# A change to a kernel

A Trainium2 kernel in raw Bass. Each change is traced through the code before it is run; then its result is given, and at the end why.

## The inputs

From the reference program:

~~~python
D_MODEL = 1024
BATCH = 1
SEQ = 256
DEPTH = 2
DEC_BATCH = 8
DEC_SEQ = 1
PAST_LEN = 2048
PAGE_SIZE = 128
MIX_WIDTH = D_MODEL
HG_WIDTH = 3 * D_MODEL // 8
HG_DK = 64
HG_DV = 64
HG_HEADS = HG_WIDTH // HG_DV
RET_WIDTH = 3 * D_MODEL // 8
RET_DV = 64
RET_HEADS = RET_WIDTH // RET_DV
RET_DK = RET_DV // 2
RET_QK = RET_HEADS * RET_DK
S5_WIDTH = MIX_WIDTH - HG_WIDTH - RET_WIDTH
S5_GROUP = 16
S5_GROUPS = S5_WIDTH // S5_GROUP
S5_STATE = 64
D_FF = 4 * D_MODEL
IN_WIDTH = 4 * HG_WIDTH + 2 * RET_QK + 2 * RET_WIDTH + S5_WIDTH
CHUNK = 16
ROPE_BASE = 10000.0
EPS = 1e-5
ALPHA = (2.0 * DEPTH) ** 0.25
BETA = (8.0 * DEPTH) ** -0.25
kernel_name = "hymba_hgrn2_retnet_s5_deepnorm_step"
~~~

The reference program's inputs, by name, type and shape:

~~~text
x_prompt: float32 [1, 256, 1024]
x_sample: float32 [8, 1, 1024]
state_hgrn: float32 [2, 8, 6, 64, 64]
state_ret: float32 [2, 8, 6, 32, 64]
state_s5_re: float32 [2, 8, 16, 64]
state_s5_im: float32 [2, 8, 16, 64]
w_in: float32 [2, 1024, 2944]
hgrn_lb_logits: float32 [2, 384]
hgrn_norm_w: float32 [2, 64]
ret_norm_w: float32 [2, 384]
s5_log_dt: float32 [2, 16]
s5_a_re: float32 [2, 16, 64]
s5_a_im: float32 [2, 16, 64]
s5_b_re: float32 [2, 16, 64, 16]
s5_b_im: float32 [2, 16, 64, 16]
s5_c_re: float32 [2, 16, 16, 64]
s5_c_im: float32 [2, 16, 16, 64]
s5_d: float32 [2, 256]
s5_glu_w: float32 [2, 256, 256]
s5_glu_b: float32 [2, 256]
w_out: float32 [2, 1024, 1024]
ln1_w: float32 [2, 1024]
ln1_b: float32 [2, 1024]
w_up: float32 [2, 1024, 4096]
w_down: float32 [2, 4096, 1024]
ln2_w: float32 [2, 1024]
ln2_b: float32 [2, 1024]
~~~

## The kernel

This version passes the check below. Parts that the changes do not touch are left out, as marked.

~~~python
from contextlib import ExitStack
import numpy as np
import concourse.bass as bass
from concourse import mybir
ALU = mybir.AluOpType
ACT = mybir.ActivationFunctionType
F32 = mybir.dt.float32
F32R = mybir.dt.float32r
U8 = mybir.dt.uint8
DEPTH = 2
D_MODEL = 1024
SEQ = 256
NSAMP = 8
PAST_LEN = 2048
T = SEQ + NSAMP
KT = D_MODEL // 128
# ... lines 17 to 21 left out
FF_TILES = 32
# ... lines 23 to 30 left out
SU, HF, HQ, HI, RQ, RK, RV, HGT, RG = 0, 2, 5, 8, 11, 13, 15, 18, 21
# ... lines 32 to 35 left out
UP_B = DOWN_A + 2 * KT
DOWN_B = UP_B + FF_TILES // 2
N_CHUNKS = DOWN_B + 2 * KT
# ... lines 39 to 53 left out
PV = {}
_at = 0
for _name, _n in (("log_dt", 8), ("a_re", 8), ("a_im", 8), ("d", 2), ("glu_b", 2), ("hg_norm", 1), ("ret_norm", 3),
                  ("ln1_w", 8), ("ln1_b", 8), ("ln2_w", 8), ("ln2_b", 8), ("logits", 3)):
# ... lines 58 to 62 left out
for _name, _n in (("ident", 128), ("head_mean", 128), ("model_mean", 128), ("cos", T), ("sin", T),
                  ("decay", HEADS * 256), ("k_decay", 512), ("gamma", 2), ("eps", 1), ("pair_sum", 2), ("quad_sum", 4), ("steps", S5_CHUNKS)):
# ... lines 65 to 69 left out
def _plan(step, *names, layers=range(DEPTH)):
    for layer in layers:
        PLAN[layer][step] += names
# ... lines 73 to 89 left out
for _l in range(DEPTH):
# ... lines 91 to 101 left out
    _plan((18, 10)[_l], ("glu", 0), ("glu", 1), layers=(_l,))
    _plan(15 + _s, ("hg_far", 0), ("hg_far", 1), layers=(_l,))
    _plan(16, ("tr_rk", 0), ("tr_rk", 1), ("ret_score", 0), ("ret_score", 1), layers=(_l,))
    _plan(16 + _s, ("tr_hkd", 0), ("tr_hkd", 1), layers=(_l,))
    _plan(17, ("ret_score", 2), ("ret_score", 3), layers=(_l,))
    _plan(18, ("tr_rv_sample",), ("tr_rk_sample",), ("tr_rv", 0), ("tr_rv", 1), ("ret_score", 4), ("ret_score", 5), layers=(_l,))
    _plan(17 + _s, ("hg_o_sample",), ("hg_o", 0), ("hg_o", 1), ("hg_o", 2), ("hg_state",), layers=(_l,))
    _plan(19 + _s, ("hg_ms",), layers=(_l,))
    if _l:
        _plan(21, ("hg_rs", 0), ("hg_rs", 1), ("hg_rs", 2), layers=(_l,))
_plan(20, ("ret_kv", 0), ("ret_kv", 1), ("ret_o", 0), ("ret_o", 1), ("ret_o", 2), ("ret_state",))
_plan(21, ("ret_o_sample",))
# ... lines 114 to 121 stand in the diff
_plan(OUT0 + 7, ("ln1_mu", 3), ("ln1_sq", 3))
BEHIND_SEVEN = 4
_plan(UP_A, *[(_n, _k) for _k in range(4, KT) for _n in ("ln1_mu", "ln1_sq")])
# ... lines 125 to 133 stand in the diff
BY_ROW_TILE = ("hg_level", "hg_far", "ret_score")
UNITS_DONE = {}
for _at in UNIT_ORDER:
# ... lines 137 to 142 stand in the diff
          y_out, hg_p_out, rt_p_out, s5_p_out, hg_s_out, rt_s_out, s5_s_out):
    with ExitStack() as ctx:
        def sb(name, shape, dt=F32):
            return ctx.enter_context(nc.sbuf_tensor(name, shape, dt))
        def sem(name):
            return ctx.enter_context(nc.semaphore(name))
# ... lines 149 to 151 left out
        a_high = sb("a_high", [128, KT, T], F32R)
        a_low = sb("a_low", [128, KT, T], F32R)
        X1 = sb("X1", [128, KT, T])
# ... lines 155 to 175 left out
        with ExitStack() as residual_stream:
            X = residual_stream.enter_context(nc.sbuf_tensor("X", [128, KT, T], F32))
            with ExitStack() as mixers:
                def msb(name, shape, dt=F32):
                    return mixers.enter_context(nc.sbuf_tensor(name, shape, dt))
# ... lines 181 to 189 left out
        with ExitStack() as mlp:
            def fsb(name, shape, dt=F32):
                return mlp.enter_context(nc.sbuf_tensor(name, shape, dt))
# ... lines 193 to 228 left out
        sq0 = flat(KT * T, KT * T + T)
        sq_r = flat(KT * T + T, KT * T + 2 * T)
        ln1_shift, ln1_d, ln1_rs = (late[:, 4874 + T * i:4874 + T * i + T] for i in range(3))
        pre_high = [pre_a[:, k, :] for k in range(KT)]
        pre_low = [pre_a[:, KT, :], pre_a[:, KT + 1, :]] + [pre_x[:, WIDE * i:WIDE * i + WIDE] for i in range(KT - 2)]
        sq = flat(0, KT * T).rearrange("p (a b) -> p a b", a=KT)
        def cv(name):
            a, n = CV[name]
            return consts[:, a:a + n]
        def pv(l, name):
            a, n = PV[name]
            return vecs[:, l, a:a + n]
# ... lines 241 to 265 left out
        unit_done = sem("unit_done")
# ... lines 267 to 289 left out
        rsd_ready = sem("rsd_ready")
        hrs_ready = sem("hrs_ready")
        rrs_ready = sem("rrs_ready")
# ... lines 293 to 299 stand in the diff
        xsq_ready = sem("xsq_ready")
        columns_ready = sem("columns_ready")
        prehigh_ready = sem("prehigh_ready")
# ... lines 303 to 306 left out
        sums_ready = sem("sums_ready")
        linear_ready = sem("linear_ready")
        linear_relu = sem("linear_relu")
# ... lines 310 to 316 stand in the diff
        stp_ready = sem("stp_ready")
        dve_step = sem("dve_step")
        par_ready = sem("par_ready")
# ... lines 320 to 340 left out
        gelarg_ready = sem("gelarg_ready")
        gelu_done = sem("gelu_done")
        glu_done = sem("glu_done")
# ... lines 344 to 353 stand in the diff
        s5fin_ready = sem("s5fin_ready")
        cleared = sem("cleared")
        outs = {n: sem("stored_" + n) for n in ("y", "hg_p", "rt_p", "s5_p", "hg_s", "rt_s", "s5_s")}
# ... lines 357 to 359 left out
        def wait_unit(eng, l, name):
# ... lines 361 to 363 left out
            elif name[0] == "hg_far":
# ... lines 365 to 367 left out
            else:
                eng.wait_ge(unit_done, UNITS_DONE[l, name])
        def bank(l, name):
            return mix_bank[unit_index(l, name) % MIX_BANKS]
# ... lines 372 to 378 left out
        def dense_tile(eng, l, c):
            eng.wait_ge(chunk_done, l * N_CHUNKS + c + 1)
# ... lines 381 to 384 left out
        def _(sp):
            sp.dma_start(vecs[:, :, :], vectors).then_inc(vecs_loaded, 16)
            for n in range(DEPTH * N_CHUNKS):
                if n == 2:
                    sp.wait_ge(x_loaded[3], 16)
# ... lines 390 to 398 stand in the diff
                pool.dma_start(S_hg[:, :, :, :], state_hg[l]).then_inc(states_loaded, 16)
                pool.dma_start(S_rt[:, :, :, :], state_rt[l]).then_inc(states_loaded, 16)
            def own_block(l, i):
# ... lines 402 to 406 left out
                elif i == 5:
                    wait_unit(pool, l, ("tr_hkd", 1))
                elif l:
                    wait_unit(pool, l - 1, ("ret_kv", 1))
                src = vs_tok[:, i // 3, 128 * (i % 3):128 * (i % 3) + 128]
# ... lines 412 to 427 left out
            for l in range(DEPTH):
# ... lines 429 to 431 left out
                else:
                    pool.wait_ge(chunk_done, l * N_CHUNKS)
                    pool.memset(level_space, 0.0).then_inc(cleared, 1)
                for k in range(N_IN):
                    if k > 2:
                        pool.wait_ge(chunk_done, l * N_CHUNKS + k - 2)
# ... lines 438 to 444 left out
                    if k == (21, 18)[l]:
                        pool.wait_ge(shg_ready, 3 * l + 3)
                        pool.dma_start(hg_s_out[l], S_hg[:, :, :, :]).then_inc(outs["hg_s"], 16)
                        pool.wait_ge(s5fin_ready, 2 * l + 2)
                        pool.dma_start(s5_p_out[l], s5fin[:, :, :]).then_inc(outs["s5_p"], 16)
                        pool.dma_start(s5_s_out[l], s5xs[:, :, :, :]).then_inc(outs["s5_s"], 16)
                pool.wait_ge(srt_ready, 2 * l + 2)
                pool.dma_start(rt_s_out[l], S_rt[:, :, :, :]).then_inc(outs["rt_s"], 16)
# ... lines 453 to 458 stand in the diff
                    pool.dma_start(mats[:, :], matrices[l + 1]).then_inc(mats_loaded, 16)
                    pool.wait_ge(outs["hg_s"], 16 * (l + 1))
                    pool.wait_ge(outs["rt_s"], 16 * (l + 1))
# ... lines 462 to 467 stand in the diff
        def _(pe):
            def unit(l, name):
                g = unit_index(l, name)
                need(pe, unit_free[g % MIX_BANKS], g // MIX_BANKS)
                return mix_bank[g % MIX_BANKS]
            def s5_tab_in(l, u):
# ... lines 474 to 476 left out
                b = unit(l, u)
# ... lines 478 to 480 left out
                mm.then_inc(unit_done, 1)
            def s5_tab_near(l, u):
# ... lines 483 to 492 left out
                mm.then_inc(unit_done, 1)
            def s5_sel(l, u):
# ... lines 495 to 500 left out
                mm.then_inc(unit_done, 1)
            def s5_in(l, u):
# ... lines 503 to 511 left out
                mm.then_inc(unit_done, 1)
            def s5_in_sample(l, u):
# ... lines 514 to 520 left out
                mm.then_inc(unit_done, 1)
            def s5_out(l, u):
# ... lines 523 to 537 left out
            def s5_out_sample(l, u):
# ... lines 539 to 545 left out
                mm.then_inc(unit_done, 1)
            def transposes(l, u, src, rows, cols):
# ... lines 548 to 550 left out
                mm.then_inc(unit_done, 1)
# ... lines 552 to 596 left out
            def hg_level(l, u):
# ... lines 598 to 604 left out
                for f in range(3):
                    for t in range(2):
                        for i in range(4 if r < PACKED_LEVELS else 2 if r == 5 else 1):
                            to = BLOCK * i if r < PACKED_LEVELS else 64 * i
# ... lines 609 to 636 left out
            def hg_kv(l, u):
# ... lines 638 to 644 left out
                mm.then_inc(unit_done, 1)
            def ret_kv(l, u):
# ... lines 647 to 649 left out
                for h in range(4 * i, min(4 * i + 4, HEADS)):
# ... lines 651 to 654 left out
                    if h in (3, 5):
                        mm.then_inc(unit_done, 1)
            def hg_o(l, u):
# ... lines 658 to 670 left out
                mm.then_inc(unit_done, 1)
            def hg_o_sample(l, u):
# ... lines 673 to 678 left out
                mm.then_inc(unit_done, 1)
            def ret_o_sample(l, u):
# ... lines 681 to 686 left out
                mm.then_inc(unit_done, 1)
# ... lines 688 to 699 left out
            def ret_state(l, u):
# ... lines 701 to 709 left out
                mm.then_inc(unit_done, 1)
            def ret_o(l, u):
# ... lines 712 to 722 left out
                mm.then_inc(unit_done, 1)
            def glu(l, u):
# ... lines 725 to 728 left out
                mm.then_inc(unit_done, 1)
            def head_mean(l, u, src):
                b = unit(l, u)
                pe.matmul(b[:, 0:T], cv("head_mean"), src, start=True, stop=True).then_inc(unit_done, 1)
            def head_power(l, u, w):
# ... lines 734 to 737 left out
                mm.then_inc(unit_done, 1)
            def head_spread(l, u, w):
# ... lines 740 to 745 left out
                mm.then_inc(unit_done, 1)
# ... lines 747 to 749 left out
            def hg_rs(l, u):
# ... lines 751 to 755 left out
            def ret_var(l, u):
                pe.wait_ge(rsq_ready, 3 * l + 3)
                head_power(l, u, 1)
# ... lines 759 to 776 stand in the diff
                pe.wait_ge(ready, n)
                mm = pe.matmul(b[:, 0:T], cv("model_mean"), src[:, k, :], start=(k == first), stop=(k == last))
                if k == last:
                    mm.then_inc(unit_done, 1)
            def ln1_shift_(l, u):
                partial_mean(l, u, xraw_ready, 4 * l + u[1] + 1, X1, 0, 1)
            def ln1_mu(l, u):
# ... lines 784 to 798 stand in the diff
                bnk = stream_bank[g % STREAM_BANKS]
                first = c < DOWN_A or (UP_B <= c < DOWN_B) or (c - DOWN_A) % 2 == 0
                last = c < DOWN_A or (UP_B <= c < DOWN_B) or (c - DOWN_A) % 2 == 1
# ... lines 802 to 805 left out
                down = DOWN_A <= c < UP_B or c >= DOWN_B
                width = WIDE if UP_A <= c < DOWN_A else T
                for kk in kks:
                    if down:
                        k = kk + (0 if first else 8)
                        xh, xl = h_high[:, k, :], h_low[:, k, :]
                        if c in (DOWN_A, DOWN_A + 1, DOWN_B, DOWN_B + 1):
                            pe.wait_ge(h_ready, 32 * l + (FF_HALF if c >= DOWN_B else 0) + k + 1)
# ... lines 814 to 818 left out
                    else:
                        k = MIX_ORDER[kk] if OUT0 <= c < UP_A else kk
                        xh, xl = a_high[:, k, :], a_low[:, k, :]
                        if c in (0, OUT0, UP_B):
                            pe.wait_ge(a_ready, 24 * l + 8 * (0, OUT0, UP_B).index(c) + kk + 1)
# ... lines 824 to 855 left out
        def _(act):
            def tile(l, c):
                return dense_tile(act, l, c)
            def got(l, name):
                wait_unit(act, l, name)
                return bank(l, name), unit_freed(l, name)
            def copied(s, n, freed):
                act.wait_ge(s, n)
                act.sem_inc(freed, 1)
            def split_high(n):
# ... lines 866 to 870 left out
                act.activation(w_high[:, n % SPLIT_SLOTS, :], w_raw[:, n % RAW_SLOTS, :], ACT.Copy).then_inc(high_ready, 1)
            def s5_dt(l):
                act.activation(par[:, 0, :], pv(l, "log_dt"), ACT.Exp).then_inc(act_params, 1)
# ... lines 874 to 879 left out
            def table_copies(l, lx, part):
                if part == 0:
                    for t in range(4):
                        b, fu = got(l, ("s5_tab_in", lx, t))
                        act.activation(tab_in[:, 2 * t:2 * t + 2, :, :], b[:, :].rearrange("p (j r n) -> p j r n", j=2, r=2), ACT.Copy).then_inc(tab_ready, 1)
                        copied(tab_ready, 12 * lx + t + 1, fu)
                else:
                    for h in range(2):
                        b, fu = got(l, ("s5_tab_near", lx, h))
                        bv = b[:, :].rearrange("p (j n) -> p j n", j=4)
                        for i in range(S5_STEP):
                            rows = slice(32 * i, 32 * i + 32)
                            act.activation(s5_near[rows, 4 * h:4 * h + 4, 32 * i:128], bv[rows, :, 32 * i:128], ACT.Copy).then_inc(tab_ready, 1)
                        copied(tab_ready, 12 * lx + 4 * h + 8, fu)
            def near_top(l, r):
                n = 32 if r == 5 else 64
                for h in range(2):
                    b, fu = got(l, ("hg_level", r, h))
                    bv = b[:, 0:6 * n].rearrange("p (f t c) -> p f t c", f=HG_FT, t=2)
                    for at in (0, 64) if r == 5 else (0,):
                        act.activation(near[at:at + n, h, :, :, at + n:at + 2 * n], bv[at:at + n, :, :, :], ACT.Copy).then_inc(near_top_ready, 1)
                    copied(near_top_ready, 10 * l + (2 * h + 2 if r == 5 else 9 + h), fu)
            def near_unpack(l):
                act.wait_ge(near_ready, 10 * l + 10)
                for i in range(4):
                    rows = slice(BLOCK * i, BLOCK * i + BLOCK)
                    act.activation(near[rows, :, :, :, BLOCK * i:BLOCK * i + BLOCK],
                                   near_packed[rows, :, :, :].rearrange("p h (f t) c -> p h f t c", t=2), ACT.Copy).then_inc(near_top_ready, 1)
            def gate_sigmoid(l, i):
                p, _ = tile(l, HGT + i)
                act.activation(gates[:, i, :], p, ACT.Sigmoid).then_inc(gsig_ready, 1)
            def mixer_work(l, c):
                if HF < c <= HF + 3:
# ... lines 913 to 916 left out
                    act.activation(sig_n[:, i, :], p, ACT.Sigmoid, scale=-1.0).then_inc(sig_ready, 1)
# ... lines 918 to 987 left out
                if c == (19, 11)[l]:
                    for m in range(2):
                        b, fu = got(l, ("glu", m))
                        act.activation(gel[:, m, :], b[:, 0:T], ACT.Sigmoid, bias=pv(l, "glu_b")[:, m:m + 1]).then_inc(gel_ready, 1)
                        copied(gel_ready, 3 * l + m + 2, fu)
                if c == 16 + s:
                    for h in range(2):
                        b, fu = got(l, ("hg_far", h))
                        act.activation(far[:, h, :, :], b[:, 0:384].rearrange("p (a b) -> p a b", a=3), ACT.Copy).then_inc(far_ready, 1)
                        copied(far_ready, 2 * l + h + 1, fu)
                if c == 17 + s:
                    for t in range(2):
                        b, fu = got(l, ("tr_hkd", t))
                        act.activation(kt_hg[:, t, :], b[:, 0:384], ACT.Copy).then_inc(kt_ready, 1)
                        copied(kt_ready, 2 * l + t + 1, fu)
                if c == 18 + s:
                    b, fu = got(l, ("hg_o_sample",))
                    pv_ = b[:, 0:24].rearrange("p (f b h) -> p f b h", f=3, b=4)
                    for h in range(2):
                        for bb in range(2):
                            dst = MIX[64 * h:64 * h + 64, 0:3, SEQ:T].rearrange("p f (b c) -> p f b c", c=2)[:, :, :, bb]
                            act.activation(dst, pv_[64 * bb:64 * bb + 64, :, :, h], ACT.Copy).then_inc(ohg_copied, 1)
                    copied(ohg_copied, 7 * l + 4, fu)
                    for ft in range(3):
                        b, fu = got(l, ("hg_o", ft))
                        act.activation(MIX[:, ft, 0:SEQ], b[:, 0:SEQ], ACT.Copy).then_inc(ohg_copied, 1)
                        copied(ohg_copied, 7 * l + 4 + ft + 1, fu)
                        act.activation(head_sq[:, ft, :], MIX[:, ft, :], ACT.Square).then_inc(hsq_ready, 1)
                    b, fu = got(l, ("hg_state",))
                    if l:
                        act.wait_ge(outs["hg_p"], 16 * l)
                        act.wait_ge(outs["rt_p"], 16 * l)
                    act.activation(st_p[:, 0:3, :], b[:, 0:192].rearrange("p (a b) -> p a b", a=3), ACT.Copy).then_inc(stp_ready, 1)
                    copied(stp_ready, 3 * l + 1, fu)
                if c == 19:
                    b, fu = got(l, ("tr_rv_sample",))
                    act.activation(vs_tok[:, 1, :], b[0:NSAMP, 0:384], ACT.Copy).then_inc(vs_ready, 1)
                    copied(vs_ready, 2 * l + 2, fu)
                    b, fu = got(l, ("tr_rk_sample",))
                    act.activation(kr_tok, b[0:NSAMP, 0:256], ACT.Copy).then_inc(ks_ready, 1)
                    copied(ks_ready, 2 * l + 2, fu)
                    for t in range(2):
                        b, fu = got(l, ("tr_rv", t))
                        act.activation(V_tok[:, t, 1, :], b[:, 0:384], ACT.Copy).then_inc(vtok_ready, 1)
# ... lines 1032 to 1034 left out
                if c == 21:
                    for ft in range(3):
                        b, fu = got(l, ("ret_o", ft))
                        act.activation(MIX[:, 3 + ft, 0:SEQ], b[:, 0:SEQ], ACT.Copy).then_inc(ort_copied, 1)
                        copied(ort_copied, 11 * l + ft + 1, fu)
                    b, fu = got(l, ("ret_state",))
                    act.activation(st_p[:, 3, :], b[:, 0:64], ACT.Copy).then_inc(stp_ready, 1)
                    act.activation(st_p[0:64, 4, :], b[0:64, 64:128], ACT.Copy).then_inc(stp_ready, 1)
                    copied(stp_ready, 3 * l + 3, fu)
                if c == 22:
                    b, fu = got(l, ("ret_o_sample",))
                    pq = b[:, 0:32].rearrange("p (i b h) -> p i b h", i=2, b=4)
                    for hp in range(2):
                        for bb in range(2):
                            dst = MIX[64 * hp:64 * hp + 64, 3:6, SEQ:T].rearrange("p f (b c) -> p f b c", c=2)[:, :, :, bb]
                            src = pq[64 * bb:64 * bb + 64, :, :, :]
                            act.activation(dst[:, 0:2, :], src[:, 0, :, hp::2].rearrange("p b h -> p h b"), ACT.Copy).then_inc(ort_copied, 1)
                            act.activation(dst[:, 2, :], src[:, 1, :, hp], ACT.Copy).then_inc(ort_copied, 1)
                    copied(ort_copied, 11 * l + 11, fu)
                if c == 23:
                    for ft in range(3):
                        act.wait_ge(orc_ready, 3 * l + ft + 1)
                        act.activation(head_sq[:, 3 + ft, :], MIX[:, 3 + ft, :], ACT.Square).then_inc(rsq_ready, 1)
            def head_root(l, name, w, ready):
                b, fu = got(l, name)
                act.activation(head_sd[:, w, 0:2, :], b[:, 0:12].rearrange("p (t h) -> p t h", t=2), ACT.Sqrt, scale=1.0 / 64, bias=cv("eps")).then_inc(ready, 1)
                act.activation(head_sd[0:NSAMP, w, 2, :], b[0:NSAMP, 12:18], ACT.Sqrt, scale=1.0 / 64, bias=cv("eps")[0:NSAMP]).then_inc(ready, 1)
                copied(ready, 2 * l + 2, fu)
            def split_a(l, m, ready, n):
                act.wait_ge(ready, n)
                act.activation(a_high[:, m, :], MIX[:, m, :], ACT.Copy).then_inc(ahigh_ready, 1)
            def mixer_end(l):
                act.wait_ge(chunk_done, l * N_CHUNKS + N_IN)
# ... lines 1068 to 1075 left out
            def ln1_columns(l):
                at, _ = PV["ln1_w"]
                act.activation(pre_a[:, 0:KT, T:WIDE].rearrange("p k j -> p j k"), vecs[:, l, at:at + 2 * KT].rearrange("p (j k) -> p j k", j=2), ACT.Copy).then_inc(columns_ready, 1)
            def ln1_scaled(l, m):
                act.wait_ge(xc_ready, 8 * l + m + 1)
                act.activation(pre_high[m][:, 0:T], X1[:, m, :], ACT.Copy, scale=pv(l, "ln1_w")[:, m:m + 1]).then_inc(prehigh_ready, 1)
            def ln1_square(l, m):
                act.activation(sq[:, m, :], X1[:, m, :], ACT.Square).then_inc(xsq_ready, 1)
            def ln1_mean(l):
                b, fu = got(l, ("ln1_mu",))
                act.activation(ln1_d, b[:, 0:T], ACT.Copy).then_inc(mean_ready, 1)
                act.activation(sq0, b[:, 0:T], ACT.Square).then_inc(mean_ready, 1)
                copied(mean_ready, 2 * l + 2, fu)
            def ln1_deviation(l):
                act.wait_ge(var_ready, l + 1)
                act.activation(sq0, sq_r, ACT.Sqrt, bias=cv("eps")).then_inc(deviation_ready, 1)
            def ln1_step(l, c):
                if c == OUT0 + 4:
                    b, fu = got(l, ("ln1_shift",))
                    act.activation(ln1_shift, b[:, 0:T], ACT.Copy, scale=float(KT / 2)).then_inc(shift_ready, 1)
# ... lines 1096 to 1103 left out
                if c == UP_A:
                    ln1_mean(l)
            def ln1_output(l, m):
                act.wait_ge(xn_ready, 8 * l + m + 1)
# ... lines 1108 to 1128 stand in the diff
                act.activation(row_sums[:, m % 2, :], stream_bank[g % STREAM_BANKS][:, T:WIDE], ACT.Copy).then_inc(sums_ready, 1)
            def linear_hidden(l, m):
                n = 16 * l + m
                act.wait_ge(linear_ready, n + 1)
                act.activation(relu[:, m % 2, :], relu[:, m % 2, :], ACT.Relu, scale=-1.0, bias=row_sums[:, m % 2, 1:2]).then_inc(linear_relu, 1)
# ... lines 1134 to 1136 left out
                act.activation(h_full[:, m % 2, :], relu[:, m % 2, :], ACT.Square).then_inc(linear_full, 1)
                act.wait_ge(linear_full, n + 1)
                act.activation(h_high[:, m, :], h_full[:, m % 2, :], ACT.Copy).then_inc(hhigh_ready, 1)
            def hidden(l, m):
# ... lines 1141 to 1148 left out
                act.activation(h_high[:, m % FF_HALF, :], h_full[:, m % 2, :], ACT.Copy).then_inc(hhigh_ready, 1)
            for m in range(0, KT, 2):
                act.dma_start(X[:, m:m + 2, :], xT[:, m:m + 2, :]).then_inc(x_loaded[m // 2], 16)
# ... lines 1152 to 1157 left out
            for m in range(KT):
                if m % 2 == 0:
                    act.wait_ge(x_loaded[m // 2], 16)
                act.activation(a_high[:, m, :], X[:, m, :], ACT.Copy).then_inc(ahigh_ready, 1)
            split_high(1)
            for l in range(DEPTH):
                for c in range(N_CHUNKS):
# ... lines 1165 to 1170 stand in the diff
                            mixer_end(l)
                    elif c <= UP_A:
                        ln1_step(l, c)
                    elif c <= DOWN_A:
# ... lines 1175 to 1187 left out
                    elif c < UP_B:
                        if c == DOWN_A + 1:
                            ln1_output(l, 0)
                        elif (c - DOWN_A) % 2 == 0:
                            ln1_output(l, (c - DOWN_A) // 2)
                        if c == DOWN_A + 11 and l + 1 < DEPTH:
# ... lines 1194 to 1199 stand in the diff
        @block.vector
        def _(dve):
            last = {"sem": None, "n": 0}
            count = {}
            def put(ins, s=None):
                s = dve_step if s is None else s
                count[s.name] = count.get(s.name, 0) + 1
                ins.then_inc(s, 1)
                last["sem"], last["n"] = s, count[s.name]
            def settle():
                dve.wait_ge(last["sem"], last["n"])
            def chain(ins, s=None):
                put(ins, s)
                settle()
            def free(s):
                settle()
                dve.sem_inc(s, 1)
            def got(l, name):
                wait_unit(dve, l, name)
                return bank(l, name), unit_freed(l, name)
            def tile(l, c):
                return dense_tile(dve, l, c)
            tt, ts, stt, cp = dve.tensor_tensor, dve.tensor_scalar, dve.scalar_tensor_tensor, dve.tensor_copy
# ... lines 1223 to 1230 left out
            def split_a(l, part, k, src, m):
                dve.wait_ge(ahigh_ready, 24 * l + 8 * part + k + 1)
                put(tt(a_low[:, m, :], src[:, m, :], a_high[:, m, :].bitcast(F32), ALU.subtract), a_ready)
            def s5_tables(l):
# ... lines 1235 to 1323 left out
                for d in range(S5_STEP):
                    src, dst = tab_out[:, :, :, d, :], tab_out[:, :, :, d + 1, :]
# ... lines 1326 to 1333 left out
                for i in range(S5_STEP - 1, 0, -1):
                    src, dst = s5_pow_in[l][:, :, :, i, :], s5_pow_in[l][:, :, :, i - 1, :]
# ... lines 1336 to 1515 left out
            def mixer_work(l, c):
# ... lines 1517 to 1580 left out
                if c == (23, 22)[l]:
                    settle()
                    put(tt(MIX[:, 0:3, :], MIX[:, 0:3, :], gates[:, 0:3, :], ALU.mult))
                    head_scale(l, "hg_rs", 0, hmix_ready)
            def mixer_end(l):
                for k in range(5):
                    split_a(l, 1, k, MIX, MIX_ORDER[k])
                output_gate(l, 5)
                dve.wait_ge(rsq_ready, 3 * l + 3)
                settle()
                put(tt(MIX[:, 3:6, :], MIX[:, 3:6, :], gates[:, 3:6, :], ALU.mult))
                head_inverse(l, 1, rsd_ready, rrs_ready)
                head_scale(l, "ret_rs", 1, rmix_ready)
                for k in range(5, KT):
# ... lines 1595 to 1600 stand in the diff
                    settle()
                    put(tt(X1[:, m, :], X[:, m, :], p, ALU.add), xc_ready)
                free(fr)
            def shift(l, m):
                put(tt(X1[:, m, :], X1[:, m, :], ln1_shift, ALU.subtract), xc_ready)
            def shifted_input(l, m):
                put(stt(X[:, m, :], X[:, m, :], ALPHA, ln1_shift, ALU.mult, ALU.subtract))
            def columns_low(l, ks):
                at, _ = PV["ln1_w"]
# ... lines 1610 to 1648 left out
            def linear(l, m):
                dve.wait_ge(sums_ready, 16 * l + m + 1)
                p, fr = tile(l, UP_A + m)
                put(stt(relu[:, m % 2, :], ln1_d, row_sums[:, m % 2, 0:1], p, ALU.mult, ALU.subtract))
                free(fr)
                if m == 0:
                    dve.wait_ge(deviation_ready, l + 1)
                    chain(dve.reciprocal(ln1_rs, sq0))
                put(tt(relu[:, m % 2, :], relu[:, m % 2, :], ln1_rs, ALU.mult), linear_ready)
            def ln1_scale(l, m):
                chain(tt(X1[:, m, :], X1[:, m, :], ln1_d, ALU.subtract))
# ... lines 1660 to 1667 stand in the diff
                put(stt(X[:, m, :], X1[:, m, :], ALPHA, p, ALU.mult, ALU.add))
                free(fr)
            def hidden(l, m):
                n = FF_HALF * l + m - FF_HALF
                dve.wait_ge(relu_ready, n + 1)
                put(tt(h_full[:, m % 2, :], relu[:, m % 2, :], relu[:, m % 2, :], ALU.mult), hfull_ready)
            def hidden_low(l, m):
# ... lines 1675 to 1697 stand in the diff
            chain(tt(low[:, 2, :], lg[0], low[:, 4, :], ALU.subtract))
            chain(tt(low[:, 3, :], lg[1], low[:, 4, :], ALU.subtract))
            first_table = s5_tables(0)
            def pieces(n):
                for _ in range(n):
# ... lines 1703 to 1705 left out
            for m in range(KT):
                split_a(0, 0, m, X, m)
# ... lines 1708 to 1719 left out
            for l in range(DEPTH):
                for c in range(N_CHUNKS):
# ... lines 1722 to 1743 left out
                    elif c < UP_B:
                        m = (c - DOWN_A) // 2
                        if (c - DOWN_A) % 2:
                            if m + 1 < KT:
                                ln1_scale(l, m + 1)
                            split_a(l, 2, m, X1, m)
                        else:
                            half_down(l, m - 1)
                    elif c <= DOWN_B:
                        if c == UP_B:
                            half_down(l, KT - 1)
# ... lines 1755 to 1762 stand in the diff
                        run(table)
                    if c == N_CHUNKS - 1:
                        residual_down(l, KT - 1)
# ... lines 1766 to 1785 left out
    def put(name, value):
        a, n = CV[name]
        c[:, a:a + n] = value
# ... lines 1789 to 1830 left out
    def put(name, value):
        at, n = PV[name]
        vec[:, :, at:at + n] = value
# ... lines 1834 to 1884 left out
~~~

## The check

Each version is built for the chip and then run in the instruction-level simulator with its race detector on. The run must end, and the outputs must be finite and agree with the reference within bounds. A version can fail by a data race, a semaphore race, a deadlock, NaN or inf, wrong values, a read of memory that it has not written, or a refusal by the build. The simulator fills memory that was never written with NaN and refuses most reads of bytes that still belong to an earlier tile.

## Change 1, to the kernel above

~~~diff
--- before.py
+++ after.py
@@ -114,8 +114,12 @@
 _plan(22, ("ret_mu", 0), ("ret_mu", 1), ("ret_mu", 2))
 _plan(22, ("hg_rs", 0), ("hg_rs", 1), ("hg_rs", 2), layers=(0,))
 _plan(OUT0, ("ret_var",), ("ret_rs", 0), ("ret_rs", 1), ("ret_rs", 2))
-for _k in range(KT - 2):
-    _plan(DOWN_B + 2 * _k + 3, ("ln_mu_part", _k))
+_plan(DOWN_B + 5, ("ln2_shift", 0), ("ln2_shift", 1))
+_plan(DOWN_B + 9, ("ln2_mu", 2), ("ln2_sq", 0), ("ln2_sq", 1), ("ln2_sq", 2))
+for _k in range(3, KT - 1):
+    _plan(DOWN_B + 2 * _k + 3, ("ln2_mu", _k))
+    _plan(min(DOWN_B + 2 * _k + 5, N_CHUNKS - 1), ("ln2_sq", _k))
+_plan(N_CHUNKS - 1, ("ln2_mu", KT - 1), ("ln2_sq", KT - 1))
 _plan(OUT0 + 2, ("ln1_shift", 0))
 _plan(OUT0 + 3, ("ln1_shift", 1))
 _plan(OUT0 + 6, ("ln1_sq", 0), ("ln1_sq", 1), ("ln1_mu", 2), ("ln1_sq", 2))
@@ -125,9 +129,10 @@
 for _l in range(DEPTH - 1):
     _plan(TABLES_AT, *[("s5_tab_in", _l + 1, _t) for _t in range(4)], layers=(_l,))
     _plan(TABLES_AT + 1, *[("s5_tab_near", _l + 1, _h) for _h in range(2)], layers=(_l,))
-_plan(N_CHUNKS - 1, ("ln2_mu",), ("ln2_var",))
-UNITS_OF = {"s5_out": lambda u: [], "ln_mu_part": lambda u: [], "ln1_shift": lambda u: [u[:1]] if u[1] == 0 else [],
-            "ln1_mu": lambda u: [u[:1]] if u[1] == 2 else [], "ln1_sq": lambda u: [u[:1]] if u[1] == 0 else [],
+UNITS_OF = {"s5_out": lambda u: [],
+            **{_n + "_shift": lambda u: [u[:1]] if u[1] == 0 else [] for _n in ("ln1", "ln2")},
+            **{_n + "_mu": lambda u: [u[:1]] if u[1] == 2 else [] for _n in ("ln1", "ln2")},
+            **{_n + "_sq": lambda u: [u[:1]] if u[1] == 0 else [] for _n in ("ln1", "ln2")},
             "hg_first": lambda u: [("hg_level", 0, h) for h in range(2)] if u[1] == 0 else []}
 UNIT_ORDER = [(_l, u) for _l in range(DEPTH) for c in range(N_CHUNKS) for u in PLAN[_l][c] for u in UNITS_OF.get(u[0], lambda u: [u])(u)]
 UNIT_AT = {u: n for n, u in enumerate(UNIT_ORDER)}
@@ -137,6 +142,7 @@
     if _at[1][0] not in BY_ROW_TILE:
         UNITS_DONE[_at] = len(UNITS_DONE) + 1
 MIX_BANKS = 4
+BY_POOL = 3
 BLOCK = 32
 PACKED_LEVELS = 5
 def build(nc, xT, weights, vectors, matrices, constants, level_masks, state_hg, state_rt, state_s5,
@@ -293,7 +299,6 @@
         gel_ready = sem("gel_ready")
         act_params = sem("act_params")
         softmax_exp = sem("softmax_exp")
-        lnsq_ready = sem("lnsq_ready")
         xraw_ready = sem("xraw_ready")
         shift_ready = sem("shift_ready")
         xc_ready = sem("xc_ready")
@@ -310,7 +315,18 @@
         linear_full = sem("linear_full")
         xn_ready = sem("xn_ready")
         x1_ready = sem("x1_ready")
-        lnsd_ready = sem("lnsd_ready")
+        raw2_ready = sem("raw2_ready")
+        shift2_ready = sem("shift2_ready")
+        xc2_ready = sem("xc2_ready")
+        xsq2_ready = sem("xsq2_ready")
+        mean2_ready = sem("mean2_ready")
+        mean2_copied = sem("mean2_copied")
+        var2_ready = sem("var2_ready")
+        deviation2_ready = sem("deviation2_ready")
+        pool_centred = sem("pool_centred")
+        scaled2_ready = sem("scaled2_ready")
+        x2_ready = sem("x2_ready")
+        y_ready = sem("y_ready")
         relu_ready = sem("relu_ready")
         hhigh_ready = sem("hhigh_ready")
         ahigh_ready = sem("ahigh_ready")
@@ -344,10 +360,6 @@
         orc_ready = sem("orc_ready")
         hmix_ready = sem("hmix_ready")
         rmix_ready = sem("rmix_ready")
-        res_ready = sem("res_ready")
-        lnc_ready = sem("lnc_ready")
-        lns_ready = sem("lns_ready")
-        ln_ready = sem("ln_ready")
         hfull_ready = sem("hfull_ready")
         h_ready = sem("h_ready")
         a_ready = sem("a_ready")
@@ -390,9 +402,10 @@
                 if n >= RAW_SLOTS:
                     wait_low(sp, n - RAW_SLOTS)
                 sp.dma_start(w_raw[:, n % RAW_SLOTS, :], weights[n // N_CHUNKS, n % N_CHUNKS]).then_inc(raw_loaded[n % RAW_SLOTS], 16)
-            sp.wait_ge(ln_ready, 8 * DEPTH)
-            sp.dma_start(y_out, X[:, :, :]).then_inc(outs["y"], 16)
-            sp.wait_ge(outs["y"], 16)
+            for m in range(0, KT, 2):
+                sp.wait_ge(y_ready, m + 2)
+                sp.dma_start(y_out[:, m:m + 2, :], X[:, m:m + 2, :]).then_inc(outs["y"], 16)
+            sp.wait_ge(outs["y"], 16 * KT // 2)
         @block.gpsimd
         def _(pool):
             def load_states(l):
@@ -453,6 +466,11 @@
                 pool.wait_ge(stp_ready, 3 * l + 3)
                 pool.dma_start(hg_p_out[l], st_p[:, 0:3, :]).then_inc(outs["hg_p"], 16)
                 pool.dma_start(rt_p_out[l], st_p[:, 3:5, :]).then_inc(outs["rt_p"], 16)
+                def centre():
+                    pool.wait_ge(mean2_copied, l + 1)
+                    for m in range(BY_POOL, KT):
+                        pool.wait_ge(xc2_ready, 8 * l + m + 1)
+                        pool.tensor_tensor(X[:, m, :], X[:, m, :], ln1_d, ALU.subtract).then_inc(pool_centred, 1)
                 if l + 1 < DEPTH:
                     wait_unit(pool, l, ("glu", 1))
                     pool.wait_ge(table_ready, l + 1)
@@ -462,6 +480,7 @@
                     pool.wait_ge(qshg_ready, l + 1)
                     pool.wait_ge(qsrt_ready, l + 1)
                     load_states(l + 1)
+                centre()
             for n in ("hg_p", "rt_p", "s5_p", "hg_s", "rt_s", "s5_s"):
                 pool.wait_ge(outs[n], 16 * DEPTH)
         @block.tensor
@@ -759,18 +778,6 @@
             def ret_rs(l, u):
                 pe.wait_ge(rrs_ready, 2 * l + 2)
                 head_spread(l, u, 1)
-            def ln_mu_part(l, u):
-                k = u[1]
-                b = unit(l, ("ln2_mu",)) if k == 0 else bank(l, ("ln2_mu",))
-                pe.wait_ge(res_ready, 8 * l + k + 1)
-                pe.matmul(b[:, 0:T], cv("model_mean"), X[:, k, :], start=(k == 0), stop=False)
-            def model_mean(l, u, ready, src):
-                mean = ready is res_ready
-                b = bank(l, u) if mean else unit(l, u)
-                for k in range(KT - 2 if mean else 0, KT):
-                    pe.wait_ge(ready, 8 * l + k + 1)
-                    mm = pe.matmul(b[:, 0:T], cv("model_mean"), src[:, k, :], start=(k == 0), stop=(k == KT - 1))
-                mm.then_inc(unit_done, 1)
             def partial_mean(l, u, ready, n, src, first, last):
                 name, k = u
                 b = unit(l, (name,)) if k == first else bank(l, (name,))
@@ -784,15 +791,17 @@
                 partial_mean(l, u, xc_ready, 8 * l + u[1] + 1, X1, 2, KT - 1)
             def ln1_sq(l, u):
                 partial_mean(l, u, xsq_ready, 8 * l + u[1] + 1, sq, 0, KT - 1)
+            def ln2_shift(l, u):
+                partial_mean(l, u, raw2_ready, 3 * l + u[1] + 1, X, 0, 1)
             def ln2_mu(l, u):
-                model_mean(l, u, res_ready, X)
-            def ln2_var(l, u):
-                model_mean(l, u, lnsq_ready, sq)
+                partial_mean(l, u, xc2_ready, 8 * l + u[1] + 1, X, 2, KT - 1)
+            def ln2_sq(l, u):
+                partial_mean(l, u, xsq2_ready, 8 * l + u[1] + 1, X1, 0, KT - 1)
             units = dict(s5_tab_in=s5_tab_in, s5_tab_near=s5_tab_near, s5_sel=s5_sel, s5_in=s5_in, s5_in_sample=s5_in_sample, s5_out=s5_out, s5_out_sample=s5_out_sample, tr_hi=tr_hi, tr_hi_sample=tr_hi_sample,
                          tr_rv=tr_rv, tr_rv_sample=tr_rv_sample, tr_hk_sample=tr_hk_sample, tr_rk_sample=tr_rk_sample, tr_rk=tr_rk, tr_hkd=tr_hkd,
                          hg_first=hg_first, hg_level=hg_level, hg_far=hg_far, hg_state=hg_state, hg_kv=hg_kv, ret_kv=ret_kv, hg_o=hg_o, hg_o_sample=hg_o_sample,
                          ret_o_sample=ret_o_sample, ret_score=ret_score, ret_state=ret_state, ret_o=ret_o, glu=glu, hg_ms=hg_ms, ret_mu=ret_mu,
-                         ret_var=ret_var, hg_rs=hg_rs, ret_rs=ret_rs, ln_mu_part=ln_mu_part, ln1_shift=ln1_shift_, ln1_mu=ln1_mu, ln1_sq=ln1_sq, ln2_mu=ln2_mu, ln2_var=ln2_var)
+                         ret_var=ret_var, hg_rs=hg_rs, ret_rs=ret_rs, ln1_shift=ln1_shift_, ln1_mu=ln1_mu, ln1_sq=ln1_sq, ln2_shift=ln2_shift, ln2_mu=ln2_mu, ln2_sq=ln2_sq)
             def dense(l, c, kks):
                 n = l * N_CHUNKS + c
                 g = l * N_TILES + tile_index(c)
@@ -1108,21 +1117,35 @@
                 act.activation(X1[:, m, :], X1[:, m, :], ACT.Identity, bias=pv(l, "ln1_b")[:, m:m + 1]).then_inc(x1_ready, 1)
                 act.wait_ge(x1_ready, 8 * l + m + 1)
                 act.activation(a_high[:, m, :], X1[:, m, :], ACT.Copy).then_inc(ahigh_ready, 1)
+            def ln2_square(l, m):
+                act.wait_ge(xc2_ready, 8 * l + m + 1)
+                act.activation(X1[:, m, :], X[:, m, :], ACT.Square).then_inc(xsq2_ready, 1)
+            def ln2_step(l, c):
+                k = c - DOWN_B
+                if k == 6:
+                    b, fu = got(l, ("ln2_shift",))
+                    act.activation(ln1_shift, b[:, 0:T], ACT.Copy, scale=float(KT / 2)).then_inc(shift2_ready, 1)
+                    copied(shift2_ready, l + 1, fu)
+                if k == 8:
+                    for m in range(3):
+                        ln2_square(l, m)
+                elif k > 8 and k % 2:
+                    ln2_square(l, (k - 3) // 2)
             def norm(l):
+                ln2_square(l, KT - 1)
+                b, fu = got(l, ("ln2_mu",))
+                act.activation(ln1_d, b[:, 0:T], ACT.Copy).then_inc(mean2_copied, 1)
+                copied(mean2_copied, l + 1, fu)
+                act.activation(sq0, ln1_d, ACT.Square).then_inc(mean2_ready, 1)
+                act.wait_ge(var2_ready, l + 1)
+                act.activation(sq0, sq_r, ACT.Sqrt, bias=cv("eps")).then_inc(deviation2_ready, 1)
                 for m in range(KT):
-                    act.wait_ge(lnc_ready, 8 * l + m + 1)
-                    act.activation(sq[:, m, :], X[:, m, :], ACT.Square).then_inc(lnsq_ready, 1)
-                b, fu = got(l, ("ln2_var",))
-                act.activation(sq[:, 0, :], b[:, 0:T], ACT.Sqrt, bias=cv("eps")).then_inc(lnsd_ready, 1)
-                copied(lnsd_ready, l + 1, fu)
-                for m in range(KT):
-                    n = 8 * l + m + 1
-                    act.wait_ge(lns_ready, n)
-                    act.activation(X[:, m, :], sq[:, m, :] if m else sq0, ACT.Identity, scale=pv(l, "ln2_w")[:, m:m + 1],
-                                   bias=pv(l, "ln2_b")[:, m:m + 1]).then_inc(ln_ready, 1)
-                    if l < DEPTH - 1:
-                        act.wait_ge(ln_ready, n)
-                        act.activation(a_high[:, m, :], X[:, m, :], ACT.Copy).then_inc(ahigh_ready, 1)
+                    act.wait_ge(scaled2_ready, 8 * l + m + 1)
+                    to, done = (a_high, ahigh_ready) if l + 1 < DEPTH else (X, y_ready)
+                    act.activation(to[:, m, :], X[:, m, :], ACT.Identity, bias=pv(l, "ln2_b")[:, m:m + 1]).then_inc(done, 1)
+            def ln2_output(l, m):
+                act.wait_ge(a_ready, 24 * (l + 1) + m + 1)
+                act.activation(X[:, m, :], X[:, m, :], ACT.Identity, bias=pv(l, "ln2_b")[:, m:m + 1]).then_inc(x2_ready, 1)
             def linear_sums(l, m):
                 act.wait_ge(chunk_done, l * N_CHUNKS + UP_A + m + 1)
                 g = l * N_TILES + tile_index(UP_A + m)
@@ -1165,6 +1188,9 @@
                     split_high(l * N_CHUNKS + c + AHEAD)
                     if c < N_IN:
                         mixer_work(l, c)
+                        if l and c in (1, 2, 3, 4):
+                            ln2_output(l - 1, 2 * c - 2)
+                            ln2_output(l - 1, 2 * c - 1)
                         if l == 0 and c == ROT_AT:
                             s5_rot(0)
                         if c == N_IN - 1:
@@ -1194,6 +1220,8 @@
                             s5_rot(l + 1)
                     elif UP_B < c <= DOWN_B:
                         hidden(l, c - 1 - UP_B + FF_HALF)
+                    if c > DOWN_B:
+                        ln2_step(l, c)
                     if c in (TABLES_AT + 1, TABLES_AT + 2) and l + 1 < DEPTH:
                         table_copies(l, l + 1, c - TABLES_AT - 1)
                 norm(l)
@@ -1595,6 +1623,8 @@
                     split_a(l, 1, k, MIX, MIX_ORDER[k])
             def residual(l, m):
                 p, fr = tile(l, OUT0 + m)
+                if l and m == 0:
+                    dve.wait_ge(x2_ready, 8 * l)
                 if m < 4:
                     put(stt(X1[:, m, :], X[:, m, :], ALPHA, p, ALU.mult, ALU.add), xraw_ready)
                 else:
@@ -1660,8 +1690,24 @@
                 put(stt(X1[:, m, :], X1[:, m, :], pv(l, "ln1_w")[:, m:m + 1], ln1_rs, ALU.mult, ALU.mult), xn_ready)
             def residual_down(l, m):
                 p, fr = tile(l, DOWN_B + 2 * m + 1)
-                put(tt(X[:, m, :], X[:, m, :], p, ALU.add), res_ready)
+                put(tt(X[:, m, :], X[:, m, :], p, ALU.add), raw2_ready if m < 3 else xc2_ready)
                 free(fr)
+            def ln2_shifted(l, m, s=None):
+                put(tt(X[:, m, :], X[:, m, :], ln1_shift, ALU.subtract), s)
+            def ln2_step(l, c):
+                k = c - DOWN_B
+                if k % 2 == 0:
+                    residual_down(l, k // 2 - 1)
+                if k == 7:
+                    dve.wait_ge(shift2_ready, l + 1)
+                    for m in range(3):
+                        ln2_shifted(l, m, xc2_ready)
+                    ln2_shifted(l, 3)
+                    settle()
+                if k == 9:
+                    for m in range(4, KT):
+                        ln2_shifted(l, m)
+                    settle()
             def half_down(l, m):
                 p, fr = tile(l, DOWN_A + 2 * m + 1)
                 dve.wait_ge(x1_ready, 8 * l + m + 1)
@@ -1675,23 +1721,30 @@
                 dve.wait_ge(hhigh_ready, 32 * l + m + 1)
                 put(tt(h_low[:, m % FF_HALF, :], h_full[:, m % 2, :], h_high[:, m % FF_HALF, :].bitcast(F32), ALU.subtract), h_ready)
             def norm(l):
-                b, fu = got(l, ("ln2_mu",))
-                for m in range(KT):
-                    put(tt(X[:, m, :], X[:, m, :], b[:, 0:T], ALU.subtract), lnc_ready)
-                free(fu)
-                dve.wait_ge(lnsd_ready, l + 1)
-                chain(dve.reciprocal(sq_r, sq[:, 0, :]))
+                def centred(m):
+                    put(tt(X[:, m, :], X[:, m, :], ln1_d, ALU.subtract))
+                dve.wait_ge(mean2_copied, l + 1)
+                centred(0)
+                ms, fs = got(l, ("ln2_sq",))
+                dve.wait_ge(mean2_ready, l + 1)
+                put(tt(sq_r, ms[:, 0:T], sq0, ALU.subtract), var2_ready)
+                free(fs)
+                for m in range(1, BY_POOL):
+                    centred(m)
+                dve.wait_ge(deviation2_ready, l + 1)
+                chain(dve.reciprocal(sq_r, sq0))
                 def scaled(m):
-                    put(tt(sq[:, m, :] if m else sq0, X[:, m, :], sq_r, ALU.mult), lns_ready)
+                    if m >= BY_POOL:
+                        dve.wait_ge(pool_centred, (KT - BY_POOL) * l + m - BY_POOL + 1)
+                    put(stt(X[:, m, :], X[:, m, :], pv(l, "ln2_w")[:, m:m + 1], sq_r, ALU.mult, ALU.mult), scaled2_ready)
                 scaled(0)
                 scaled(1)
                 for m in range(KT):
                     if m + 2 < KT:
                         scaled(m + 2)
                     if l + 1 < DEPTH:
-                        split_a(l + 1, 0, m, X, m)
-                if l == DEPTH - 1:
-                    settle()
+                        dve.wait_ge(ahigh_ready, 24 * (l + 1) + m + 1)
+                        put(stt(a_low[:, m, :], X[:, m, :], pv(l, "ln2_b")[:, m:m + 1], a_high[:, m, :].bitcast(F32), ALU.add, ALU.subtract), a_ready)
             dve.wait_ge(vecs_loaded, 16)
             lg = [pv(l, "logits") for l in range(DEPTH)]
             chain(tt(low[:, 4, :], lg[0], lg[1], ALU.max))
@@ -1755,8 +1808,8 @@
                         else:
                             hidden(l, c - 1 - UP_B + FF_HALF)
                             hidden_low(l, c - 1 - UP_B + FF_HALF)
-                    elif (c - DOWN_B) % 2 == 0:
-                        residual_down(l, (c - DOWN_B) // 2 - 1)
+                    else:
+                        ln2_step(l, c)
                     if c in TABLE_PIECES:
                         next(table, None)
                     if c == TABLES_AT:
~~~

### Trace

1. Hunks in order.
- Plan: `ln_mu_part` gives way to `ln2_shift` 0,1 at DOWN_B+5, `ln2_mu` 2..7 and `ln2_sq` 0..7; mix banks.
- `UNITS_OF`: three ln2 units per layer, formerly two. `BY_POOL = 3`.
- Semaphores: six removed, twelve added.
- SP: y stored in four DMAs on `y_ready`.
- Pool: `centre()` does `X -= ln1_d` for m 3..7.
- PE: `partial_mean` over X and X1.
- ACT: `ln2_square` into X1, `ln2_step`, new `norm`, `ln2_output`; reuses `ln1_shift`, `ln1_d`, `sq0`, `sq_r`.
- ACT loop: `ln2_output` at c 1..4, `ln2_step` for c > DOWN_B.
- DVE: `x2_ready` wait, `residual_down` split over two semaphores, `ln2_step`, new `norm`.

2. Counts. N_CHUNKS = DOWN_B+16, so k = c−DOWN_B runs 1..15. DVE issues `residual_down` m=0,1,2 at k=2,4,6, giving `raw2_ready` 3l+1..3l+3; PE needs 3l+1, 3l+2. `xc2_ready`: k=7 gives 8l+1..3 (shifted m 0..2); residuals m=3,4,5,6 at k=8,10,12,14 give 4..7; m=7 at c = N_CHUNKS−1 gives 8. Index m+1 matches. ACT squares: 0..2 at k=8, then (k−3)//2 = 3,4,5,6 at k=9,11,13,15, and 7 in `norm`: `xsq2_ready` 8 per layer, in order. `pool_centred` 5 per layer; m=3, l=1 needs 6. `x2_ready` gets 8 during l=1 and `residual` needs 8. `y_ready` m+2 = 2,4,6,8, final `16 * KT // 2` = 64 for four DMAs. All agree.

3. Plan order and deadlock. The `_k` loop puts `ln2_mu` 3 at +9, 4 at +11, 5 at +13, 6 at +15, and `ln2_sq` 3 at +11, 4 at +13, 5 and 6 at +15, then mu 7, sq 7. First and last flags fall on mu 2/7, sq 0/7. `ln2_mu` 3 at +9 needs residual 3, which needs chunk DOWN_B+7: earlier. `ln2_shift` at +5 needs chunk +3. ACT at k=15 needs `xc2_ready` 7, from chunk +13. The old `ln2_mu` at N_CHUNKS−1 already needed residual 7, so units of that step follow the chunk. Where units sit within a chunk, and AHEAD, are left out. Banks: shift, mu, sq are three consecutive units, three of four banks; shift is freed at k=6. TABLES_AT is left out. No cycle appears in the printed lines.

4. Arithmetic. shift = (KT/2) × partial mean of tiles 0,1. `ln2_mu` sums shifted tiles 2..7 only; the shifted tiles 0,1 have partial mean m01 − 2·shift/8 = 0, so the omission is exact. Variance = E[x²] − d². Tiles 3..7 are shifted before their residual: m=3 at k=7 before k=8, m=4..7 at k=9 before k=10, each followed by `settle()`. The values are right.

5. ACT `norm`: `ln1_d` write, `copied(mean2_copied, l + 1, fu)` waits on it, then `Square` reads it: ordered. Sqrt rewrites `sq0` after `var2_ready`, which follows DVE's read. `ln2_square` overwrites X1[m]; its last readers, `half_down` and `split_a`, precede DVE's `xc2_ready` increments, with `settle()` calls between.

6. PE shift against the shifting write. PE reads X[0], X[1]; ACT copies after `got`; DVE has `dve.wait_ge(shift2_ready, l + 1)` before `ln2_shifted`. X[2] residual at k=6 is settled by `free(fr)`. Closed.

7. Does centring overwrite X before its readers finish? Readers of shifted X: PE `ln2_mu` (2..7), ACT squares (0..7). `mean2_copied` follows `got(("ln2_mu",))`, so PE is done. For ACT: Pool waits only on `mean2_copied` and `xc2_ready`, with no `xsq2_ready` wait. Does the copy's completion cover `ln2_square(l, 7)`, issued just before? In PE order, sq 6 precedes mu 7, so `unit_done` for mu is behind the wait on `xsq2_ready` 8l+7: squares 0..6 are covered by semaphores. Square 7 is needed only by sq 7, after mu 7. So the read of X[7] by ACT and Pool's write of X[7] are linked only by ACT queue order. The Trainium skill, "PSUM — Partial Sum Buffer", states that the ScalarE queue is strict FIFO and engine-attached updates fire on completion. `mean2_copied` is attached to the later activation, which streams its input after the earlier one has streamed its own. The count on `xsq2_ready` itself relies on the same in-order completion. On that footing the write-after-read is ordered, though thinly.

8. DVE `norm`. `centred(0)` follows residual 7 and its `free`. `centred(1)`, `centred(2)` go to `dve_step`; `chain(reciprocal)` settles on a later `dve_step` count, covering them before `scaled`. `centred(0)` is in the same count. The reciprocal overwrites `sq_r` after `deviation2_ready`, so Sqrt has read it. `scaled(m≥3)` waits on `pool_centred`. `a_low[m]` reads X[m] after `ahigh_ready`, which follows `scaled2_ready`: ordered.

9. `pool_centred` on GpSimd: five independent tiles, each core on its own partitions, so no cross-core read. Operands are SBUF, assuming `late` is SBUF as its ACT and DVE use suggests; `tensor_tensor` is legal there. Could `centre()` block layer l+1 Pool work? It sits after `load_states(l + 1)` and before `pool.wait_ge(chunk_done, l * N_CHUNKS)`, which already holds Pool to the end of the layer. Does `late` alias `level_space`? The memset now follows `centre()` on Pool with only the chunk wait; the allocation is left out. `sq0` and `sq_r` were live there in the old `norm`; `ln1_d` was not, and is last read by Pool's fifth subtract and DVE `centred(2)`. This is an open exposure, undecidable from the printed lines.

10. `ln2_output` rewrites X[m] after `a_ready` 24(l+1)+m+1, DVE's last read; ACT's earlier read of X[m] is behind `ahigh_ready`. `a_ready` order holds: part 0 of layer 1 gives 25..32. `residual` reads X after `x2_ready` 8; `shifted_input` placement is left out, and needs `ln1_shift` from later residuals. X overlaps mlp storage by its `ExitStack` (`pre_x` suggests so), used from OUT0 onward, after c=4.

11. `a_high` is F32R, written by `ACT.Identity` with bias rather than Copy; the Trainium skill does not say whether the build distinguishes these. It is overwritten after UP_B chunks, long finished. `a_low` = X + b − high, the same split as before.

12. `ln1_shift` rewritten at k=6: earlier readers ran near OUT0, behind many chunk waits. `ln1_d` rewritten in `norm` after `ln1_scale` 7, settled by `chain`. Last layer: y DMAs follow `y_ready`; the dropped final `settle()` is covered since ACT consumes all `scaled2_ready`. `outs["y"]` is waited only at its full 64. Semaphore growth of six is small against the 256 on the core, of which some are reserved.

13. Weighing. No fault is certain. The riskiest access is Pool's write of X[7] against ACT's square of X[7], closed by `pool.wait_ge(mean2_copied, l + 1)` through ScalarE's FIFO order; next come the unseen aliasing of `late` and banks near TABLES_AT. The forecast is a pass, with a data race the likeliest alternative.

Verdict before the run: it passes the check (chance of passing: 62 in 100).

### Result

The version passed the check. It also gave the right result on a Trainium2 chip.

## Why change 1 passed

A near version failed with a data race:

~~~text
PsumBankConflict: PSUM bank conflict (core 0): Activation READ(mix3) and the earlier DVE READ(mix3) both use PSUM bank 6, partitions 0-31, and nothing orders them: the earlier instruction is DVE instruction #621 and engine Activation is only synchronized with DVE instructions through #620.
Prior Instruction I-10949 : DVE TensorTensor wait:S[unit_done]>=62 out=[dt.float32@X_set:[[2112, 128], [1, 264]]] in=[dt.float32@X_set:[[2112, 128], [1, 264]], dt.float32@mix3_set:[[512, 128], [1, 264]]] op=AluOpType.subtract  update:S[dve_step]++1
[cut]
~~~

From that version to this one:

~~~diff
--- before.py
+++ after.py
@@ -1134,7 +1134,8 @@
             def norm(l):
                 ln2_square(l, KT - 1)
-                b, _ = got(l, ("ln2_mu",))
-                act.activation(sq0, b[:, 0:T], ACT.Square).then_inc(mean2_ready, 1)
+                b, fu = got(l, ("ln2_mu",))
                 act.activation(ln1_d, b[:, 0:T], ACT.Copy).then_inc(mean2_copied, 1)
+                copied(mean2_copied, l + 1, fu)
+                act.activation(sq0, ln1_d, ACT.Square).then_inc(mean2_ready, 1)
                 act.wait_ge(var2_ready, l + 1)
                 act.activation(sq0, sq_r, ACT.Sqrt, bias=cv("eps")).then_inc(deviation2_ready, 1)
@@ -1721,7 +1722,7 @@
                 put(tt(h_low[:, m % FF_HALF, :], h_full[:, m % 2, :], h_high[:, m % FF_HALF, :].bitcast(F32), ALU.subtract), h_ready)
             def norm(l):
-                mu, fu = got(l, ("ln2_mu",))
                 def centred(m):
-                    put(tt(X[:, m, :], X[:, m, :], mu[:, 0:T], ALU.subtract))
+                    put(tt(X[:, m, :], X[:, m, :], ln1_d, ALU.subtract))
+                dve.wait_ge(mean2_copied, l + 1)
                 centred(0)
                 ms, fs = got(l, ("ln2_sq",))
@@ -1731,6 +1732,4 @@
                 for m in range(1, BY_POOL):
                     centred(m)
-                dve.wait_ge(mean2_copied, l + 1)
-                free(fu)
                 dve.wait_ge(deviation2_ready, l + 1)
                 chain(dve.reciprocal(sq_r, sq0))
~~~

The tightest place is the PSUM bank that holds `ln2_mu`. ACT needs the mean for `sq0`, DVE for `centred`, and Pool for `centre()`. Pool cannot read PSUM.

The near version let two engines read the bank. ACT read `b[:, 0:T]` while DVE ran `tt(X[:, m, :], X[:, m, :], mu[:, 0:T], ALU.subtract)`. Both were gated only by `unit_done`. The message names DVE's TensorTensor with `wait:S[unit_done]>=62`, subtracting `mix3` from X. That is likely `centred(0)`, which follows `got`. The ACT read is cut off, but is likely the `Square` into `sq0`.

The deciding rule comes from the Trainium skill, "PSUM — Partial Sum Buffer": two engines on one bank and quadrant at once collide, reads against reads included, and the readers mostly get wrong data. The message agrees. The near version on a chip: not run.

In the passing version only ACT reads that bank, once, with `act.activation(ln1_d, b[:, 0:T], ACT.Copy)`. DVE subtracts `ln1_d` after `dve.wait_ge(mean2_copied, l + 1)`. `copied(mean2_copied, l + 1, fu)` frees the bank only after the copy completes, and it holds back the `Square` of `ln1_d`. Only DVE reads the `ln2_sq` bank.

The trace in hindsight. Steps 5 and 7 carried it, though no step asked whether two engines read one bank. Step 1's count holds: six semaphores go, `lnsq_ready` among them, and twelve come, so step 12's "growth of six" holds too. Step 4's "m01 − 2·shift/8 = 0" holds: m01 is the partial mean that the matmul gives, which is shift/4. Steps 3, 9, 10 and 11 rested on left-out lines or guesses. The result settles, for this check: Pool's write of X[7], the `late` aliasing, banks near TABLES_AT, and Identity into F32R.

To carry over. When a change gives a matmul result a new consumer, list the engines that read its PSUM bank: a ScalarE read and a VectorE read of one bank and quadrant need an order between them, and a shared wait on the matmul does not give one.
